# A change to a kernel

A Trainium2 kernel in raw Bass. Each change is traced through the code before it is run; then its result is given, and at the end why.

## The inputs

From the reference program:

~~~python
D_MODEL = 1024
BATCH = 1
SEQ = 128
DEPTH = 2
DEC_BATCH = 1
DEC_SEQ = 256
PAST_LEN = 128
GRID_W = 64
N_EVEN = (DEPTH + 1) // 2
N_ODD = DEPTH // 2
EPS = 1e-6
GLA_HEADS = 4
GLA_DK = 64
GLA_DV = 128
GLA_LOWRANK = 16
GLA_GATE_TEMP = 16.0
GLA_CHUNK = 64
ATT_HEADS = 8
ATT_KV_HEADS = 2
ATT_GROUP = ATT_HEADS // ATT_KV_HEADS
ATT_HD = 64
WINDOW = 128
ATT_BLOCK = 128
ROPE_BASE = 10000.0
ROPE_AXIS_DIMS = ATT_HD // 2
NEG = -1e30
IN_WIDTHS = (GLA_HEADS * GLA_DK, GLA_HEADS * GLA_DK, GLA_HEADS * GLA_DV, GLA_HEADS * GLA_DV,
             ATT_HEADS * ATT_HD, ATT_KV_HEADS * ATT_HD, ATT_KV_HEADS * ATT_HD, 2 * GLA_LOWRANK)
IN_WIDTH = sum(IN_WIDTHS)
IN_SPLITS = tuple(int(v) for v in np.cumsum(IN_WIDTHS)[:-1])
MIX_WIDTH = GLA_HEADS * GLA_DV + ATT_HEADS * ATT_HD
RWKV_HEAD = 64
RWKV_HEADS = D_MODEL // RWKV_HEAD
W_LORA = 64
A_LORA = 64
G_LORA = 128
RWKV_LN_EPS = 64e-5
N_GROUPS = 4
EXP_PER_GROUP = 4
N_EXPERTS = N_GROUPS * EXP_PER_GROUP
TOP_K = 2
~~~

The reference program's inputs, by name, type and shape:

~~~text
x_prompt: float32 [1, 128, 1024]
x_sample: float32 [1, 256, 1024]
c: float32 [1, 1024]
cache_attn_k: float32 [1, 1, 128, 2, 64]
cache_attn_v: float32 [1, 1, 128, 2, 64]
state_gla: float32 [1, 1, 2, 4, 64, 128]
state_rwkv: float32 [1, 1, 2, 16, 64, 64]
c_ctx: float32 [1024]
ada_w: float32 [2, 1024, 6144]
ada_b: float32 [2, 6144]
norm_mix: float32 [2, 1024]
norm_ffn: float32 [2, 1024]
norm_out: float32 [1024]
ev_w_in: float32 [1, 1024, 2336]
ev_w_out: float32 [1, 1024, 1024]
gla_dec_w: float32 [1, 2, 16, 256]
gla_dec_b: float32 [1, 2, 256]
gla_norm: float32 [1, 128]
att_sink: float32 [1, 8]
rw_mu: float32 [1, 6, 1024]
rw_wr: float32 [1, 1024, 1024]
rw_wk: float32 [1, 1024, 1024]
rw_wv: float32 [1, 1024, 1024]
rw_wo: float32 [1, 1024, 1024]
rw_w0: float32 [1, 2, 1024]
rw_w1: float32 [1, 2, 1024, 64]
rw_w2: float32 [1, 2, 64, 1024]
rw_a0: float32 [1, 2, 1024]
rw_a1: float32 [1, 2, 1024, 64]
rw_a2: float32 [1, 2, 64, 1024]
rw_g1: float32 [1, 1024, 128]
rw_g2: float32 [1, 128, 1024]
rw_kk: float32 [1, 1024]
rw_ka: float32 [1, 1024]
rw_rk: float32 [1, 16, 64]
rw_lnx_w: float32 [1, 1024]
rw_lnx_b: float32 [1, 1024]
moe_w_grp: float32 [2, 1024, 4]
moe_b_grp: float32 [2, 4]
moe_w_exp: float32 [2, 1024, 16]
moe_b_exp: float32 [2, 16]
moe_w_gate: float32 [2, 16, 1024, 512]
moe_w_up: float32 [2, 16, 1024, 512]
moe_w_down: float32 [2, 16, 512, 1024]
~~~

## The kernel

This version passes the check below. Parts that the changes do not touch are left out, as marked.

~~~python
from contextlib import ExitStack
import numpy as np
import concourse.bass as bass
from concourse import mybir
F32 = mybir.dt.float32
I32 = mybir.dt.int32
U32 = mybir.dt.uint32
ALU = mybir.AluOpType
ACT = mybir.ActivationFunctionType
AX = mybir.AxisListType.X
P = 128
D = 1024
KC = D // P
# ... lines 14 to 19 left out
HD = 64
CH = 64
NCH = T // CH
# ... lines 23 to 27 left out
CAP = 96
# ... lines 29 to 31 left out
SLOTS = 2 * T
# ... lines 33 to 64 left out
LEVELS = (1, 2, 4, 8, 16, 32)
C_ID = 0
C_ONES = C_ID + P
C_HEADS = C_ONES + P
C_INCL = C_HEADS + P
C_STRICT = C_INCL + 2 * CH
C_LEV = C_STRICT + 2 * CH
# ... lines 72 to 126 left out
    for half in (0, 32):
# ... lines 128 to 139 left out
    def __init__(self, eng, sem, past=None):
        self.eng, self.sem, self.past, self.n, self.at = eng, sem, past, 0, 0
# ... lines 142 to 144 left out
    def inc(self, ins):
        ins.then_inc(self.sem, 1)
        self.n += 1
    def wait(self):
        self.eng.wait_ge(self.sem, self.at + self.n)
        if self.past is not None:
            self.eng.sem_inc(self.past, 1)
    def enter(self, i, per):
        self.start, self.per = self.n, per
        self.at = i * per
# ... lines 155 to 157 left out
        self.at = 0
def build(nc, xT, cst, rcst, vec, sinkr, ckT, cv, zgla, zrwkv, wrt, brt, dec2, wa2, wstream,
          yT, kT_out, vT_out, gla_out, rwkv_out):
    ctx = ExitStack()
    def sb(name, words):
        return ctx.enter_context(nc.sbuf_tensor(name, [P, words], F32))
    def sem(name):
        return ctx.enter_context(nc.semaphore(name))
    def lent(name):
        return nc.alloc_semaphore(name=name)
    with ctx:
# ... lines 169 to 171 left out
        C = sb("consts", C_N)
# ... lines 173 to 177 left out
        ps = ctx.enter_context(nc.psum_tensor("ps", [P, 8 * 512], F32))
# ... lines 179 to 182 left out
        ident = C[:, C_ID:C_ID + P]
        ones = C[:, C_ONES:C_ONES + P]
        heads = C[:, C_HEADS:C_HEADS + P]
        def bank(b, cols=T, at=0):
            return ps[:, b * 512 + at:b * 512 + at + cols]
# ... lines 188 to 223 left out
        def linear(pe, at, chunks, rhs, ready, freed, rhs_wait=None, last_of=2, first=0):
# ... lines 225 to 242 left out
        dve_o, act_o = Order(nc.vector, s_dve), Order(nc.scalar, s_act)
# ... lines 244 to 501 left out
        S = area(at_tmp, 3 * T, b=3, t=T)
# ... lines 503 to 644 left out
        def lanes_at(s):
            return [(a, d, n[s]) for a, (d, n) in enumerate(LANES) if s < len(n)]
        FIRST = (0, 4, 8, 10)
        halves = (slice(0, HD), slice(HD, P))
# ... lines 649 to 902 left out
        def out_block(l, at, src, end, name, done=()):
# ... lines 904 to 941 left out
        def moe_block(l, at, end, squares):
# ... lines 943 to 1021 left out
            rows = nc.dram_tensor(tag + "rows", (SLOTS + CAP + 1, D), F32).ap()
# ... lines 1023 to 1179 left out
            with nc.Block() as block:
# ... lines 1181 to 1188 left out
                def gathered_pe(pe):
# ... lines 1190 to 1196 left out
                    def turn_sorted():
# ... lines 1198 to 1202 left out
                        for g in range(12):
                            b, half = divmod(g, 2)
# ... lines 1205 to 1356 left out
                def gathered_dve(dve):
                    order = Order(dve, s_ord)
# ... lines 1359 to 1513 left out
                def general_dve(dve):
                    order = Order(dve, s_ord)
# ... lines 1516 to 1582 left out
        RT, KT, VT, GG = (area(take(KC * T), KC * T, k=KC, t=T) for _ in range(4))
# ... lines 1584 to 1596 left out
        AR = area(take(2 * U2), 2 * U2, d=2, n=NCH, x=2, i=CH)
        KB = area(take(2 * U2), 2 * U2, d=2, n=NCH, g=2, i=CH)
        assert a_[0] == KC * T
        ATF, PF, ODF = (area(take(U2), U2) for _ in range(3))
        AB, BK = (area(take(2 * U2), 2 * U2, g=2, d=2, n=NCH, i=CH) for _ in range(2))
        OS = area(take(U2), U2, x=2 * NCH, i=CH)
# ... lines 1603 to 1605 left out
        KK, KK2, KKB = (area(take(T), T) for _ in range(3))
        ZF = area(take(2 * HD), 2 * HD, d=2, v=HD)
        E = area(take(2 * NCH * (CH + 1)), 2 * NCH * (CH + 1), d=2, n=NCH, i=CH + 1)
        EW = area(take(4 * NCH), 4 * NCH, b=2, d=2, n=NCH)
        SBM = area(take(2 * CH), 2 * CH, d=2, i=CH)
        NLM = area(take(2 * 32), 2 * 32, d=2, j=32)
# ... lines 1612 to 1620 left out
        AF, DTF, SF, M1F = (spare_ring(U2) for _ in range(4))
        KBE = spare_ring(2 * U2).rearrange("p (x i) -> p x i", i=P)
        DC, DTC = (SF[:, x * T:x * T + T].rearrange("p (d n j) -> p d n j", d=2, j=32) for x in range(2))
        RM = spare_ring(2 * U2).rearrange("p (g d n i) -> p g d n i", g=2, d=2, i=CH)
        RH = spare_ring(4 * HD).rearrange("p (a v) -> p a v", a=4)
        ZV = spare_ring(2 * U2).rearrange("p (g x v) -> p g x v", g=2, v=HD)
        def dt(v):
            return v.rearrange("p (d t) -> p d t", d=2)
        def dn(v):
            return v.rearrange("p (d n i) -> p d n i", d=2, n=NCH)
        def of_pair(v, j):
            return v[:, j, :]
# ... lines 1633 to 1641 left out
        OD = dt(ODF)
        NLEV = len(LEVELS) - 1
        (s_lo, s_sg, s_kd, s_ksq, s_kss, s_kr, s_krr, s_cum, s_ex2, s_op) = (
            sem("rw_" + name) for name in (
# ... lines 1646 to 1655 stand in the diff
        def msk1(at, d):
            return C[:, at + d * CH:at + d * CH + CH].unsqueeze(1).broadcast_to([P, NCH, CH])
# ... lines 1658 to 1665 stand in the diff
            if more < w:
                to.append((more, w, ZF[halves[g]]))
            return to
        def next_state(s, g, a):
            more = len(lanes_at(s + 1))
            return ZV[halves[g], g, FIRST[s + 1] + a] if a < more else ZF[halves[g], a - more]
        def out_pool(pool, b):
            pool.wait_ge(s_rstd, b + 1)
            pool_o(pool.tensor_tensor(OD[:, 0], OD[:, 0], OD[:, 1], ALU.mult))
            pool_o(pool.tensor_scalar(OD[:, 0], OD[:, 0], pair_vec(b, 7), pair_vec(b, 8), ALU.mult, ALU.add))
            pool.wait_ge(s_bon, b + 1)
            pool_o(pool.tensor_tensor(OD[:, 0], OD[:, 0], of_pair(KT, b), ALU.add))
            pool.tensor_tensor(of_pair(OT, b), OD[:, 0], of_pair(GG, b), ALU.mult).then_inc(s_pd, 1)
        def inputs_act(act, j):
            act.activation(KK, of_pair(KT, j), ACT.Copy, scale=pair_vec(j, 4))
            act.activation(KK2, of_pair(KT, j), ACT.Square, scale=pair_vec(j, 4)).then_inc(s_ksq, 1)
        def sigmoids_act(act, j, banks, us):
            for u in us:
                act.wait_ge(s_lo, j * 4 + (u + 1))
                act.activation(dt((LDF, KKAF)[u // 2])[:, u % 2], bank(banks[u]), ACT.Sigmoid,
                               bias=pair_vec(j, u)).then_inc(s_sg, 1)
        def factors_act(act, j):
            act.wait_ge(s_sg, j * 4 + 4)
            act.activation(KDF, KKAF, ACT.Identity, bias=pair_vec(j, 9), scale=pair_vec(j, 5)).then_inc(s_kd, 1)
            act.preload_act_table_set("natural_log_exp_and_others")
        def root_act(act, j, at=SIDE):
            act.wait_ge(s_kss, j + 1)
            act.activation(KK2, bank(at), ACT.Ln, bias=C[:, C_TINY:C_TINY + 1]).then_inc(s_kr, 1)
            act.wait_ge(s_kr, j + 1)
            act.activation(KK2, KK2, ACT.Exp, scale=-0.5).then_inc(s_krr, 1)
        def exps_act(act, j):
            act.wait_ge(s_cum, j + 1)
            for d in range(2):
                act.activation(e_incl(d), dn(BF)[:, d], ACT.Exp, scale=-HALF_DECAY)
            act.activation(LDF, BF, ACT.Exp, scale=HALF_DECAY).then_inc(s_ex2, 1)
# ... lines 1701 to 1713 stand in the diff
            else:
                pool.wait_ge(s_ma, c * 3 + 3)
                pool.wait_ge(s_cc, c + 1)
            for d in range(2):
                pool_o.inc(pool.tensor_tensor(AR[:, d, :, 1, :], e_incl(d), per_chunk(of_pair(RT, j)), ALU.mult))
                pool_o.inc(pool.tensor_tensor(AR[:, d, :, 0, :], e_excl(d), per_chunk(KK), ALU.mult))
                pool_o.inc(pool.tensor_copy(EW[:, j % 2, d], E[:, d, :, CH * (1 - d)]))
            pool_o.wait()
# ... lines 1722 to 1734 stand in the diff
            for d in range(2):
                pool_o.inc(pool.tensor_tensor(KBE[:, NCH * d:NCH * d + NCH], KB[:, d].rearrange("p n g i -> p n (g i)"),
                                              EW[:, j % 2, d].unsqueeze(2).broadcast_to([P, NCH, P]), ALU.mult))
            pool_o.wait()
            pool.sem_inc(s_op2, 1)
        def scan_dve(dve, j, d):
            way = slice(None, None, 1 - 2 * d)
            dve.wait_ge(s_sg, j * 4 + (d + 1))
            ins = dve.tensor_tensor_scan(dt(BF)[:, d, way], C[:, C_KEEP:C_KEEP + T], dt(LDF)[:, d, way], 0.0,
                                         ALU.mult, ALU.add)
            if d:
                ins.then_inc(s_cum, 1)
        def lora_pe(pe, j, u, b):
# ... lines 1748 to 1754 stand in the diff
            MIX = (0, 2, 1, 4, 3, 5)
            @block.gpsimd
            def _(pool):
# ... lines 1758 to 1775 left out
            def _(dve):
# ... lines 1777 to 1782 left out
                for x, mu in enumerate(MIX):
                    if x >= 2:
                        dve.wait_ge(s_pj, done[x])
                    for k in range(KC):
                        if x == 0 and k % 4 == 0:
                            half = slice(k, k + 4)
# ... lines 1789 to 1818 left out
            def _(pe):
# ... lines 1820 to 1848 left out
                pe.wait_ge(s_wa, 16)
                for u in range(4):
                    lora_pe(pe, 0, u, FIRST_BANKS[u])
# ... lines 1852 to 1857 stand in the diff
                values(6)
                values(7)
                pe.wait_ge(s_kr, 1)
# ... lines 1861 to 1864 left out
            def _(act):
# ... lines 1866 to 1874 left out
                for m in range(16):
                    stored(m, (RT, KT)[m // 8][:, m % 8, :], bank(m % 8))
                    if m % 2 == 1:
                        act.sem_inc(w_used, 1)
                stored(16, LH[:, 0, :], bank(0), ACT.Tanh)
                stored(17, LH[:, 1, :], bank(1))
                act.sem_inc(w_used, 1)
# ... lines 1882 to 1889 left out
                for m in range(2, KC):
                    stored(19 + m, VT[:, m, :], bank(m))
                    if m % 2 == 1:
                        act.sem_inc(w_used, 1)
# ... lines 1894 to 1898 left out
                act.sem_inc(w_used, 1)
        (s_si, s_op2, s_ma, s_af, s_raw, s_m1,
         s_cc, s_inv, s_dt, s_ll, s_ls, s_lr, s_mk, s_bo, s_bon, s_rt, s_vr, s_kt, s_bk, s_rh, s_rhs, s_so, s_sv, s_sw, s_st,
         s_zu, s_zd, s_oz, s_ozc, s_out, s_os, s_osum, s_mean, s_cen, s_osq, s_var2, s_vs, s_rstd, s_pd, s_po) = (
            sem("rw_" + name) for name in (
# ... lines 1904 to 1913 left out
        s_po = [s_po, sem("rw_odd_pair_state_out")]
        s_si = [s_si, sem("rw_odd_pair_state_in")]
        with nc.Block() as block:
# ... lines 1917 to 1923 stand in the diff
                    sp.dma_start(rwkv_out[c], ZF).then_inc(s_po[c % 2], 16)
                for b in range(2):
                    sp.wait_ge(s_po[b], 16 * KC // 2)
            def squares_act(act, b):
                act.wait_ge(s_cen, b + 1)
                act.activation(OD[:, 1], OD[:, 0], ACT.Square).then_inc(s_osq, 1)
            def scale_act(act, b):
                act.wait_ge(s_var2, b + 1)
# ... lines 1932 to 1957 stand in the diff
                for x in range(3):
                    act.wait_ge(s_rt, c * 3 + (x + 1))
                    rows = bank(SIDE, 4 * P)[0:HD].rearrange("p (a g k) -> p a g k", g=2, k=HD)
# ... lines 1961 to 1976 stand in the diff
                    w, x = len(ln), FIRST[s]
                    if s:
# ... lines 1979 to 1985 stand in the diff
                        for g in range(2):
                            for a, d, n in ln:
                                last = act.activation(next_state(s, g, a), ZV[halves[g], g, x + a], ACT.Copy,
                                                      scale=EW[halves[g], c % 2, d, n:n + 1])
                        last.then_inc(s_zd, 1)
# ... lines 1991 to 2004 stand in the diff
            def _(pool):
                scaled_pool(pool, 0, None)
                for c in range(KC - 1):
                    prep_pool(pool, c + 1, c - 1 if c else None, c)
                    scaled_pool(pool, c + 1, c)
                out_pool(pool, KC - 2)
                out_pool(pool, KC - 1)
            def mask_dve(dve, c, x, g):
                h = halves[1 - g]
                if (x, g) == (0, 0):
                    dve.wait_ge(s_ma, c * 3 + 3)
                v, at = ((AB, C_STRICT), (RM, C_INCL))[x]
                ins = dve.tensor_tensor(v[h, g], MATS[h, :, :, x, :], msk(at)[h], ALU.mult)
                if (x, g) == (1, 1):
                    ins.then_inc(s_mk, 1)
            def sum_dve(dve, b):
                if b:
                    dve.wait_ge(s_pd, b)
                at = {(d, n): FIRST[s] + a for s in range(4) for a, d, n in lanes_at(s)}
                for n in range(0, NCH, 2):
                    there, back = ((at[d, n], at[d, n + 1]) for d in range(2))
                    one, two = (OS[:, p if q > p else p:(q + 1 if q > p else q - 1 if q else None):q - p]
                                for p, q in (there, back))
                    last = dve.tensor_tensor(per_chunk(OD[:, 0])[:, n:n + 2], one, two, ALU.add)
                last.then_inc(s_osum, 1)
            def centre_dve(dve, b):
# ... lines 2031 to 2126 stand in the diff
                pe.wait_ge(s_bon, b + 1)
                pe.wait_ge(s_osum, b + 1)
                pe.matmul(bank(SIDE), heads, OD[:, 0], start=True, stop=True).then_inc(s_mean, 1)
# ... lines 2130 to 2269 stand in the diff
        moe_block(1, AT_MOE1, N_TILES, squares1)
        s_yk, s_yp = sem("last_rows_ready"), sem("last_rows_normalised")
        with nc.Block() as block:
            BY_VECTOR = 6
# ... lines 2274 to 2283 left out
            def _(act):
# ... lines 2285 to 2287 left out
                act_o.wait()
# ... lines 2289 to 2350 left out
    for l, at in ((0, AT_MOE0), (1, AT_MOE1)):
# ... lines 2352 to 2383 left out
~~~

## The check

Each version is built for the chip and then run in the instruction-level simulator with its race detector on. The run must end, and the outputs must be finite and agree with the reference within bounds. A version can fail by a data race, a semaphore race, a deadlock, NaN or inf, wrong values, a read of memory that it has not written, or a refusal by the build. The simulator fills memory that was never written with NaN and refuses most reads of bytes that still belong to an earlier tile.

## Change 1, to the kernel above

~~~diff
--- before.py
+++ after.py
@@ -1646,10 +1646,12 @@
                 "lora_products_ready", "lora_sigmoids_ready", "key_factors_ready", "kk_squares_ready",
                 "kk_square_sums_ready", "kk_logs_ready", "kk_scale_ready", "log_decay_summed", "decay_exps_ready",
                 "operands_ready"))
+        s_kkb, s_zc = sem("rw_bonus_factors_ready"), sem("rw_zero_states_ready")
         pool_o = Order(nc.gpsimd, s_pool)
         NINV, NLL = 2 * (NLEV + 1), 2 * NLEV
-        LEFT_BANKS, RIGHT_BANKS, SIDE = (3, 7), (4, 5), 6
-        LORA_BANKS, FIRST_BANKS, FIRST_SIDE = (4, 5, 7, SIDE), (3, 4, 5, 6), 0
+        LEFT_BANKS, RIGHT_BANKS, SIDE = (4, 5), (4, 5), 6
+        STATE_BANK, SOLVED_BANK = 3, 7
+        LORA_BANKS, FIRST_BANKS, FIRST_SIDE = (3, 7, 3, 7), (3, 4, 5, 6), 0
         MATS = ps[:, 0:2 * U2].rearrange("p (d n x i) -> p d n x i", d=2, n=NCH, x=2)
         def msk(at):
             return C[:, at:at + 2 * CH].rearrange("p (d i) -> p d i", d=2).unsqueeze(2).broadcast_to([P, 2, NCH, CH])
@@ -1658,8 +1660,8 @@
         halves = (slice(0, HD), slice(HD, P))
         chunks = [(d, n) for d in range(2) for n in range(NCH)]
         by_d = (chunks[:NCH], chunks[NCH:])
-        def lanes_of(b, w, h):
-            return bank(b, w * HD)[h].rearrange("p (a v) -> p a v", v=HD)
+        def lanes_of(b, w, h, at=0):
+            return bank(b, w * HD, at)[h].rearrange("p (a v) -> p a v", v=HD)
         def next_states(s, g):
             w, more = len(lanes_at(s)), len(lanes_at(s + 1))
             to = [(0, more, ZV[halves[g], g, FIRST[s + 1]:FIRST[s + 1] + more])]
@@ -1701,13 +1703,11 @@
         def prep_pool(pool, j, b, c):
             k_ = of_pair(KT, j)
             kb, kkb = (v.unsqueeze(1).broadcast_to([P, 2, T]) for v in (k_, KK))
+            pool.wait_ge(s_krr, j + 1)
+            pool_o(pool.tensor_tensor(KK, KK, KK2, ALU.mult))
             pool.wait_ge(s_kd, j + 1)
             pool_o.inc(pool.tensor_tensor(dt(KDF), dt(KDF), kb, ALU.mult))
-            pool.wait_ge(s_krr, j + 1)
-            pool_o(pool.tensor_tensor(KK, KK, KK2, ALU.mult))
             pool_o.inc(pool.tensor_tensor(dt(KKAF), dt(KKAF), kkb, ALU.mult))
-            if b is not None:
-                out_pool(pool, b)
             pool.wait_ge(s_ex2, j + 1)
             if c is None:
                 pool.wait_ge(s_xm, 6)
@@ -1722,13 +1722,16 @@
             for g, h in enumerate(halves):
                 pool_o.inc(pool.tensor_tensor(KB[h, :, :, g, :], dn(KKAF)[h], dn(LDF)[h], ALU.mult))
                 pool_o.inc(pool.tensor_tensor(KB[h, :, :, 1 - g, :], dn(KDF)[h], dn(LDF)[h], ALU.mult))
-                pool_o.wait()
+            pool_o.wait()
+            pool.sem_inc(s_op, 1)
+            if b is not None:
+                out_pool(pool, b)
             if c is not None:
                 pool.wait_ge(s_bo, c + 1)
             pool_o(pool.tensor_tensor(KKB, dt(KDF)[:, 0], dt(KDF)[:, 1], ALU.add))
             pool_o(pool.tensor_scalar(KKB, KKB, pair_vec(j, 6), None, ALU.mult))
             pool_o(pool.tensor_tensor(KKB, KKB, of_pair(RT, j), ALU.mult))
-            pool.sem_inc(s_op, 1)
+            pool.sem_inc(s_kkb, 1)
         def scaled_pool(pool, j, c):
             if c is not None:
                 pool.wait_ge(s_kt, c * 3 + 3)
@@ -1748,7 +1751,6 @@
             g, d = u // 2, u % 2
             pe.matmul(bank(b), WA2[halves[d], g, j], LH[halves[d], g], start=True, stop=True).then_inc(s_lo, 1)
         def norm_pe(pe, j, at=SIDE):
-            pe.wait_ge(s_sg, j * 4 + 4)
             pe.wait_ge(s_ksq, j + 1)
             pe.matmul(bank(at), heads, KK2, start=True, stop=True).then_inc(s_kss, 1)
         with nc.Block() as block:
@@ -1852,6 +1854,7 @@
                 values(2)
                 pe.wait_ge(s_sg, 1)
                 values(3)
+                pe.wait_ge(s_sg, 4)
                 norm_pe(pe, 0, FIRST_SIDE)
                 values(4)
                 values(5)
@@ -1917,7 +1920,8 @@
             @block.sync
             def _(sp):
                 for c in range(KC):
-                    sp.wait_ge(s_af, c + 1)
+                    if c:
+                        sp.wait_ge(s_out, c * 4)
                     for g, h in enumerate(halves):
                         sp.dma_start(ZV[h, g, 0:2], zrwkv[c][h]).then_inc(s_si[c % 2], 16)
                     sp.wait_ge(s_zu, c * 3 + 2)
@@ -1932,26 +1936,22 @@
                 act.activation(OD[:, 1], bank(SIDE), ACT.Ln, bias=LNE, scale=1.0 / HD).then_inc(s_vs, 1)
                 act.wait_ge(s_vs, b + 1)
                 act.activation(OD[:, 1], OD[:, 1], ACT.Exp, scale=-0.5).then_inc(s_rstd, 1)
-            def matrices_act(act, c, j, b):
-                act.wait_ge(s_op, c + 1)
-                if j is not None:
-                    inputs_act(act, j)
-                    act.preload_act_table_set("sigmoid_and_others")
+            def raw_act(act, c):
                 act.wait_ge(s_af, c + 1)
                 act.activation(dn(ATF), MATS[:, :, :, 0, :], ACT.Copy).then_inc(s_raw, 1)
-                if j is not None:
-                    sigmoids_act(act, j, LORA_BANKS, (0, 1, 2))
+            def inverse_act(act, c, j, b):
+                for g, h in enumerate(halves):
+                    act.activation(AB[h, g], AR[h, :, :, 0, :], ACT.Copy)
+                    last = act.activation(RM[h, g], AR[h, :, :, 1, :], ACT.Copy)
+                    if g == 0 and j is not None:
+                        sigmoids_act(act, j, LORA_BANKS, (0, 1))
+                last.then_inc(s_cc, 1)
                 if b is not None:
                     squares_act(act, b)
                 if j is not None:
-                    sigmoids_act(act, j, LORA_BANKS, (3,))
+                    sigmoids_act(act, j, LORA_BANKS, (2, 3))
+                    act.wait_ge(s_kkb, c + 1)
                     factors_act(act, j)
-                for g, h in enumerate(halves):
-                    act.activation(AB[h, g], AR[h, :, :, 0, :], ACT.Copy)
-                    last = act.activation(RM[h, g], AR[h, :, :, 1, :], ACT.Copy)
-                last.then_inc(s_cc, 1)
-                if j is not None:
-                    root_act(act, j)
                     exps_act(act, j)
                 if b is not None:
                     scale_act(act, b)
@@ -1961,16 +1961,16 @@
                     for g in range(2):
                         last = act.activation(ZV[halves[1 - g], g, 4 * x:4 * x + 4], rows[:, :, g, :], ACT.Copy)
                     last.then_inc(s_vr, 1)
-                for x in range(3):
-                    act.wait_ge(s_kt, c * 3 + (x + 1))
-                    act.activation(BK.rearrange("p g d n i -> p g (d n) i")[:, :, 4 * x:4 * x + 4],
-                                   bank(x, 4 * P).rearrange("p (m g k) -> p g m k", g=2, k=HD), ACT.Copy).then_inc(s_bk, 1)
                 act.wait_ge(s_inv, c * NINV + NINV - 2)
                 for q in range(4):
                     rows, at = slice(32 * q, 32 * q + 32), 32 * (q % 2)
                     last = act.activation(dn(DTF)[rows, :, :, at:at + 32], DTC[rows], ACT.Copy)
                 last.then_inc(s_dt, 1)
-            def steps_act(act, c):
+                for x in range(3):
+                    act.wait_ge(s_kt, c * 3 + (x + 1))
+                    act.activation(BK.rearrange("p g d n i -> p g (d n) i")[:, :, 4 * x:4 * x + 4],
+                                   bank(x, 4 * P).rearrange("p (m g k) -> p g m k", g=2, k=HD), ACT.Copy).then_inc(s_bk, 1)
+            def steps_act(act, c, nx, j):
                 h = halves[0]
                 for s in range(4):
                     ln = lanes_at(s)
@@ -1979,7 +1979,7 @@
                         act.wait_ge(s_zu, c * 3 + s)
                     if s == 0:
                         act.wait_ge(s_si[c % 2], c // 2 * 32 + 32)
-                        act.wait_ge(s_af, c + 1)
+                        act.wait_ge(s_zc, c + 1)
                     if s == 1 and c:
                         act.wait_ge(s_po[(c - 1) % 2], (c + 1) // 2 * 16)
                     if s < 3:
@@ -1991,14 +1991,28 @@
                     act.wait_ge(s_so, c * 4 + (s + 1))
                     if s < 3:
                         act.wait_ge(s_zd, c * 3 + (s + 1))
-                    act.activation(ZV[h, 0, x:x + w], lanes_of(1, w, h), ACT.Copy, scale=-1.0).then_inc(s_sw, 1)
+                    act.activation(ZV[h, 0, x:x + w], lanes_of(SOLVED_BANK, w, h), ACT.Copy, scale=-1.0).then_inc(s_sw, 1)
                     act.wait_ge(s_oz, c * 4 + (s + 1))
-                    act.activation(OS[:, x:x + w], lanes_of(2, w, slice(0, P)), ACT.Copy).then_inc(s_ozc, 1)
+                    act.activation(OS[:, x:x + w], lanes_of(SOLVED_BANK, w, slice(0, P), 256), ACT.Copy).then_inc(s_ozc, 1)
+                    if s == 1 and j is not None:
+                        act.wait_ge(s_op, j)
+                        inputs_act(act, j)
+                    if s == 2 and j is not None:
+                        root_act(act, j)
+                if nx is not None:
+                    raw_act(act, nx)
+                if j is not None:
+                    act.preload_act_table_set("sigmoid_and_others")
             @block.scalar
             def _(act):
+                act.wait_ge(s_op, 1)
+                inputs_act(act, 1)
+                raw_act(act, 0)
+                root_act(act, 1)
+                act.preload_act_table_set("sigmoid_and_others")
                 for c in range(KC):
-                    matrices_act(act, c, c + 1 if c + 1 < KC else None, c - 1 if c else None)
-                    steps_act(act, c)
+                    inverse_act(act, c, c + 1 if c + 1 < KC else None, c - 1 if c else None)
+                    steps_act(act, c, c + 1 if c + 1 < KC else None, c + 2 if c + 2 < KC else None)
                 squares_act(act, KC - 1)
                 scale_act(act, KC - 1)
             @block.gpsimd
@@ -2031,96 +2045,126 @@
                 dve.wait_ge(s_mean, b + 1)
                 dve.scalar_tensor_tensor(out=OD[:, 0], in0=bank(SIDE), scalar=-1.0 / HD, in1=OD[:, 0],
                                          op0=ALU.mult, op1=ALU.add).then_inc(s_cen, 1)
-            def matrices_dve(dve, c, j, b):
+            def blocks_dve(dve, c, d):
+                if d == 0:
+                    dve.wait_ge(s_ma, c * 3 + 1)
+                block = dve.tensor_tensor(dn(AF)[:, d], MATS[:, d, :, 0, :],
+                                          SBM[:, d].unsqueeze(1).broadcast_to([P, NCH, CH]), ALU.mult)
+                if d == 0:
+                    dve_o.inc(block)
+                else:
+                    dve_o(block)
+                    dve.sem_inc(s_af, 1)
+            def first_sums_dve(dve, c, d):
+                v = dn(AF)[:, d]
+                if d == 0 and c:
+                    dve.wait_ge(s_dt, c)
+                dve_o(dve.tensor_tensor(DTC[:, d], v[:, :, 0:32], v[:, :, 32:64], ALU.add))
+                dve_o(dve.tensor_tensor(DTC[:, d], DTC[:, d], NLM[:, d].unsqueeze(1).broadcast_to([P, NCH, 32]), ALU.mult))
+            def first_level_dve(dve, d):
                 i32 = C[:, C_I32:C_I32 + 32].unsqueeze(1).broadcast_to([P, NCH, 32])
-                def split(v):
-                    return v.rearrange("p n (b j) -> p n b j", b=2)
-                def twice(v):
-                    return v.unsqueeze(2).broadcast_to([P, NCH, 2, 32])
-                def first_level(d):
-                    v = dn(AF)[:, d]
-                    dve_o(dve.tensor_tensor(DTC[:, d], v[:, :, 0:32], v[:, :, 32:64], ALU.add))
-                    dve_o(dve.tensor_tensor(DTC[:, d], DTC[:, d], NLM[:, d].unsqueeze(1).broadcast_to([P, NCH, 32]), ALU.mult))
-                    dve_o(dve.tensor_tensor(DTC[:, d], DTC[:, d], i32, ALU.add))
-                    dve.transpose(DC[:, d].rearrange("p n j -> p (n j)"),
-                                  DTC[:, d].rearrange("p n j -> p (n j)")).then_inc(s_inv, 1)
-                if b is not None:
-                    sum_dve(dve, b)
-                for g, h in enumerate(halves):
-                    dve_o.inc(dve.memset(ZV[h, g, 2:4], 0.0))
-                dve.wait_ge(s_ma, c * 3 + 1)
-                for d in range(2):
-                    dve_o.inc(dve.tensor_tensor(dn(AF)[:, d], MATS[:, d, :, 0, :],
-                                                SBM[:, d].unsqueeze(1).broadcast_to([P, NCH, CH]), ALU.mult))
-                dve_o.wait()
-                dve.sem_inc(s_af, 1)
-                first_level(0)
-                if b is not None:
-                    centre_dve(dve, b)
-                first_level(1)
-                dve.wait_ge(s_raw, c + 1)
-                dve.tensor_tensor(dn(M1F), MATS[:, :, :, 1, :], msk(C_INCL), ALU.mult).then_inc(s_m1, 1)
+                dve_o(dve.tensor_tensor(DTC[:, d], DTC[:, d], i32, ALU.add))
+                dve.transpose(DC[:, d].rearrange("p n j -> p (n j)"),
+                              DTC[:, d].rearrange("p n j -> p (n j)")).then_inc(s_inv, 1)
+            def left_dve(dve, c, n, d):
+                dve.wait_ge(s_ll, c * NLL + (2 * n - 1 + d))
+                p_ = bank(LEFT_BANKS[d], NCH * 32).rearrange("p (n j) -> p n j", j=32)
+                if n == NLEV:
+                    dve.tensor_copy(dn(PF)[:, d, :, 0:32], p_).then_inc(s_ls, 1)
+                    return
+                mask = msk1(C_LEV + 2 * (n - 1) * CH, d)
+                dve.tensor_tensor(dn(PF)[:, d].rearrange("p n (b j) -> p n b j", b=2),
+                                  p_.unsqueeze(2).broadcast_to([P, NCH, 2, 32]),
+                                  mask.rearrange("p n (b j) -> p n b j", b=2), ALU.mult).then_inc(s_ls, 1)
+            def right_dve(dve, c, n, d):
+                dve.wait_ge(s_lr, c * NLL + (2 * n - 1 + d))
+                if n == NLEV:
+                    for g in range(2):
+                        rows, at = slice(HD * g + 32 * d, HD * g + 32 * d + 32), 32 * (1 - d)
+                        last = dve.tensor_scalar(
+                            dn(DTF)[rows, d, :, at:at + 32],
+                            bank(RIGHT_BANKS[d], NCH * 32)[rows].rearrange("p (n j) -> p n j", j=32),
+                            -1.0, None, ALU.mult)
+                    last.then_inc(s_inv, 1)
+                    return
+                dtc, dc = (v[:, d].rearrange("p n j -> p (n j)") for v in (DTC, DC))
+                dve_o(dve.tensor_tensor(dtc, dtc, bank(RIGHT_BANKS[d], NCH * 32), ALU.subtract))
+                dve.transpose(dc, dtc).then_inc(s_inv, 1)
+            def inverse_dve(dve, c, j, b):
                 for n in range(1, NLEV + 1):
-                    for d in range(2):
-                        dve.wait_ge(s_ll, c * NLL + (2 * n - 1 + d))
-                        mask = msk1(C_LEV + 2 * (n - 1) * CH, d)
-                        if n < NLEV:
-                            p_ = bank(LEFT_BANKS[d], NCH * 32).rearrange("p (n j) -> p n j", j=32)
-                            dve.tensor_tensor(split(dn(PF)[:, d]), twice(p_), split(mask), ALU.mult).then_inc(s_ls, 1)
-                        else:
-                            p_ = bank(LEFT_BANKS[d], NCH * 32).rearrange("p (n j) -> p n j", j=32)
-                            dve.tensor_copy(dn(PF)[:, d, :, 0:32], p_).then_inc(s_ls, 1)
-                    if n == 1 and j is not None:
+                    left_dve(dve, c, n, 0)
+                    left_dve(dve, c, n, 1)
+                    if n == 1:
+                        if b is not None:
+                            sum_dve(dve, b)
+                        for g, h in enumerate(halves):
+                            dve_o.inc(dve.memset(ZV[h, g, 2:4], 0.0))
+                        dve_o.wait()
+                        dve.sem_inc(s_zc, 1)
+                    if n == 2 and j is not None:
                         scan_dve(dve, j, 0)
-                    if n in (2, 3):
-                        mask_dve(dve, c, n - 2, 0)
-                    for d in range(2):
-                        dve.wait_ge(s_lr, c * NLL + (2 * n - 1 + d))
-                        if n == NLEV:
-                            for g in range(2):
-                                rows, at = slice(HD * g + 32 * d, HD * g + 32 * d + 32), 32 * (1 - d)
-                                last = dve.tensor_scalar(
-                                    dn(DTF)[rows, d, :, at:at + 32],
-                                    bank(RIGHT_BANKS[d], NCH * 32)[rows].rearrange("p (n j) -> p n j", j=32),
-                                    -1.0, None, ALU.mult)
-                            last.then_inc(s_inv, 1)
-                            continue
-                        dtc, dc = (v[:, d].rearrange("p n j -> p (n j)") for v in (DTC, DC))
-                        dve_o(dve.tensor_tensor(dtc, dtc, bank(RIGHT_BANKS[d], NCH * 32), ALU.subtract))
-                        dve.transpose(dc, dtc).then_inc(s_inv, 1)
-                    if n == 1 and j is not None:
+                    if n in (3, 4):
+                        mask_dve(dve, c, n - 3, 0)
+                    right_dve(dve, c, n, 0)
+                    right_dve(dve, c, n, 1)
+                    if n == 1:
+                        dve.wait_ge(s_raw, c + 1)
+                        dve.tensor_tensor(dn(M1F), MATS[:, :, :, 1, :], msk(C_INCL), ALU.mult).then_inc(s_m1, 1)
+                        if b is not None:
+                            centre_dve(dve, b)
+                    if n == 2 and j is not None:
                         scan_dve(dve, j, 1)
-                    if n in (2, 3):
-                        mask_dve(dve, c, n - 2, 1)
-            def steps_dve(dve, c):
+                    if n in (3, 4):
+                        mask_dve(dve, c, n - 3, 1)
+            def steps_dve(dve, c, nx):
                 h = halves[1]
                 for s in range(4):
                     w, x = len(lanes_at(s)), FIRST[s]
                     dve.wait_ge(s_rh, c * 4 + (s + 1))
-                    dve.tensor_copy(RH[:, 0:w], lanes_of(0, w, slice(0, P))).then_inc(s_rhs, 1)
+                    dve.tensor_copy(RH[:, 0:w], lanes_of(STATE_BANK, w, slice(0, P))).then_inc(s_rhs, 1)
                     if s == 0:
                         dve.wait_ge(s_bo, c + 1)
                         dve.tensor_tensor(of_pair(KT, c), bank(SIDE), of_pair(VT, c), ALU.mult).then_inc(s_bon, 1)
+                    if nx is not None:
+                        if s == 2:
+                            blocks_dve(dve, nx, 1)
+                        if s == 3:
+                            first_sums_dve(dve, nx, 1)
                     dve.wait_ge(s_so, c * 4 + (s + 1))
                     if s < 3:
                         dve.wait_ge(s_zd, c * 3 + (s + 1))
-                    dve.tensor_scalar(ZV[h, 1, x:x + w], lanes_of(1, w, h), -1.0, None, ALU.mult).then_inc(s_sv, 1)
+                    dve.tensor_scalar(ZV[h, 1, x:x + w], lanes_of(SOLVED_BANK, w, h), -1.0, None, ALU.mult).then_inc(s_sv, 1)
+                    if nx is not None:
+                        if s == 2:
+                            first_sums_dve(dve, nx, 0)
+                        if s == 3:
+                            first_level_dve(dve, 1)
                     if s < 3:
                         dve.wait_ge(s_st, c * 3 + (s + 1))
                         for g in range(2):
                             for a, b, new in next_states(s, g):
-                                last = dve.tensor_tensor(new, new, lanes_of(3, w, halves[g])[:, a:b], ALU.add)
+                                last = dve.tensor_tensor(new, new, lanes_of(STATE_BANK, w, halves[g])[:, a:b], ALU.add)
                         last.then_inc(s_zu, 1)
                     dve.wait_ge(s_out, c * 4 + (s + 1))
                     dve.wait_ge(s_ozc, c * 4 + (s + 1))
-                    dve_o(dve.tensor_tensor(OS[:, x:x + w], OS[:, x:x + w], lanes_of(7, w, slice(0, P)), ALU.add))
+                    dve_o(dve.tensor_tensor(OS[:, x:x + w], OS[:, x:x + w], lanes_of(SOLVED_BANK, w, slice(0, P)), ALU.add))
                     dve.sem_inc(s_os, 1)
+                    if nx is not None:
+                        if s == 1:
+                            blocks_dve(dve, nx, 0)
+                        if s == 2:
+                            first_level_dve(dve, 0)
             @block.vector
             def _(dve):
                 dve_o.inc(dve.memset(DTF, 0.0))
+                for d in range(2):
+                    blocks_dve(dve, 0, d)
+                for d in range(2):
+                    first_sums_dve(dve, 0, d)
+                    first_level_dve(dve, d)
                 for c in range(KC):
-                    matrices_dve(dve, c, c + 1 if c + 1 < KC else None, c - 1 if c else None)
-                    steps_dve(dve, c)
+                    inverse_dve(dve, c, c + 1 if c + 1 < KC else None, c - 1 if c else None)
+                    steps_dve(dve, c, c + 1 if c + 1 < KC else None)
                 sum_dve(dve, KC - 1)
                 centre_dve(dve, KC - 1)
             def mean_pe(pe, b):
@@ -2130,140 +2174,173 @@
             def squares_pe(pe, b):
                 pe.wait_ge(s_osq, b + 1)
                 pe.matmul(bank(SIDE), heads, OD[:, 1], start=True, stop=True).then_inc(s_var2, 1)
-            def side_pe(pe, at, c, j, b):
-                if at == (1, 0) and j is not None:
+            def own_pe(pe, c, y0, y1):
+                for y in range(y0, y1):
+                    d, n = chunks[y]
+                    for g, h in enumerate(halves):
+                        mm = pe.matmul(ps[h, y * P:y * P + P], KB[h, d, n, g], AR[h, d, n], start=True, stop=True)
+                if y1 == 2 * NCH:
+                    mm.then_inc(s_ma, 1)
+            def crossed_pe(pe, c, half):
+                for d, n in by_d[half]:
+                    x = (d * NCH + n) * P
+                    for g, h in enumerate(halves):
+                        mm = pe.matmul(ps[halves[1 - g], x:x + P], KB[h, d, n, 1 - g], AR[h, d, n], start=True, stop=True)
+                mm.then_inc(s_ma, 1)
+            def value_rows_pe(pe, c, x):
+                order = [n for s in range(4) for a, d, n in lanes_at(s)]
+                for y in range(4):
+                    n = order[4 * x + y]
+                    mm = pe.transpose(bank(SIDE, P, P * y)[0:HD], of_pair(VT, c)[:, CH * n:CH * n + CH], ident)
+                mm.then_inc(s_rt, 1)
+            def operand_rows_pe(pe, c, x):
+                for y in range(4):
+                    mm = pe.transpose(bank(x, P, P * y), KBE[:, 4 * x + y], ident)
+                mm.then_inc(s_kt, 1)
+            def each(pe, o, left, right, d):
+                for n in range(NCH):
+                    for h in halves:
+                        mm = pe.matmul(bank(o, 32, 32 * n)[h], dn(left)[h, d, n], right[h, d, n], start=True, stop=True)
+                return mm
+            def left_pe(pe, c, n, d):
+                pe.wait_ge(s_inv, c * NINV + (2 * n - 1 + d))
+                if n < NLEV:
+                    mm = each(pe, LEFT_BANKS[d], AF, DC, d)
+                else:
+                    for m in range(NCH):
+                        for g in range(2):
+                            k, i = HD * g + 32 * d, HD * g + 32 * (1 - d)
+                            mm = pe.matmul(bank(LEFT_BANKS[d], 32, 32 * m)[i:i + 32],
+                                           dn(ATF)[k:k + 32, d, m, 32 * (1 - d):32 * (1 - d) + 32],
+                                           DC[k:k + 32, d, m], start=True, stop=True)
+                mm.then_inc(s_ll, 1)
+            def right_pe(pe, c, n, d):
+                pe.wait_ge(s_ls, c * NLL + (2 * n - 1 + d))
+                if n < NLEV:
+                    mm = each(pe, RIGHT_BANKS[d], PF, DTC, d)
+                else:
+                    for m in range(NCH):
+                        for g in range(2):
+                            k, i = HD * g + 32 * d, HD * g + 32 * (1 - d)
+                            mm = pe.matmul(bank(RIGHT_BANKS[d], 32, 32 * m)[k:k + 32], dn(PF)[i:i + 32, d, m, 0:32],
+                                           DTC[i:i + 32, d, m], start=True, stop=True)
+                mm.then_inc(s_lr, 1)
+            def inverse_pe(pe, c, j, b):
+                if j is not None:
                     if b is not None:
-                        pe.wait_ge(s_cen, b + 1)
-                    lora_pe(pe, j, 3, LORA_BANKS[3])
-                if at in ((1, 2), (2, 1)):
-                    if at == (1, 2):
-                        pe.wait_ge(s_m1, c + 1)
-                    for d, n in by_d[int(at == (2, 1))]:
-                        x = (d * NCH + n) * P
-                        for g, h in enumerate(halves):
-                            mm = pe.matmul(ps[halves[1 - g], x:x + P], KB[h, d, n, 1 - g], AR[h, d, n], start=True, stop=True)
-                    mm.then_inc(s_ma, 1)
-                if at == (1, 3) and j is not None:
-                    norm_pe(pe, j)
-                if at == (2, 3) and b is not None:
+                        pe.wait_ge(s_os, b * 4 + 4)
+                    lora_pe(pe, j, 0, LORA_BANKS[0])
+                    lora_pe(pe, j, 1, LORA_BANKS[1])
+                right_pe(pe, c, 1, 0)
+                right_pe(pe, c, 1, 1)
+                if b is not None:
                     if j is not None:
                         pe.wait_ge(s_kr, j + 1)
+                    mean_pe(pe, b)
+                left_pe(pe, c, 2, 0)
+                pe.wait_ge(s_m1, c + 1)
+                crossed_pe(pe, c, 0)
+                left_pe(pe, c, 2, 1)
+                crossed_pe(pe, c, 1)
+                right_pe(pe, c, 2, 0)
+                if j is not None:
+                    pe.wait_ge(s_sg, j * 4 + 2)
+                    lora_pe(pe, j, 2, LORA_BANKS[2])
+                    lora_pe(pe, j, 3, LORA_BANKS[3])
+                right_pe(pe, c, 2, 1)
+                left_pe(pe, c, 3, 0)
+                if b is not None:
                     squares_pe(pe, b)
-                if at in ((3, 0), (3, 2), (4, 0)):
-                    x = ((3, 0), (3, 2), (4, 0)).index(at)
-                    if x:
-                        pe.wait_ge(s_vr, c * 3 + x)
-                    elif b is not None:
-                        pe.wait_ge(s_vs, b + 1)
-                    else:
-                        pe.wait_ge(s_kr, j + 1)
-                    order = [n for s in range(4) for a, d, n in lanes_at(s)]
-                    for y in range(4):
-                        n = order[4 * x + y]
-                        mm = pe.transpose(bank(SIDE, P, P * y)[0:HD], of_pair(VT, c)[:, CH * n:CH * n + CH], ident)
-                    mm.then_inc(s_rt, 1)
-                if at in ((4, 1), (4, 2), (4, 3)):
-                    x = at[1] - 1
-                    if x == 0:
-                        pe.wait_ge(s_mk, c + 1)
-                        pe.wait_ge(s_op2, c + 1)
-                    for y in range(4):
-                        mm = pe.transpose(bank(x, P, P * y), KBE[:, 4 * x + y], ident)
-                    mm.then_inc(s_kt, 1)
-                if at == (5, 1):
-                    pe.wait_ge(s_vr, c * 3 + 3)
-                    pe.matmul(bank(SIDE), heads, KKB, start=True, stop=True).then_inc(s_bo, 1)
-            def matrices_pe(pe, c, j, b):
-                def each(o, left, right, d):
-                    for n in range(NCH):
-                        for h in halves:
-                            mm = pe.matmul(bank(o, 32, 32 * n)[h], dn(left)[h, d, n], right[h, d, n], start=True, stop=True)
-                    return mm
-                pe.wait_ge(s_op, c + 1)
-                for y, (d, n) in enumerate(chunks):
-                    if y == 8 and b is not None:
-                        pe.wait_ge(s_ozc, b * 4 + 4)
-                    for g, h in enumerate(halves):
-                        mm = pe.matmul(ps[h, y * P:y * P + P], KB[h, d, n, g], AR[h, d, n], start=True, stop=True)
-                mm.then_inc(s_ma, 1)
+                left_pe(pe, c, 3, 1)
+                right_pe(pe, c, 3, 0)
+                right_pe(pe, c, 3, 1)
                 if b is not None:
-                    mean_pe(pe, b)
-                if j is not None:
-                    if b is None:
-                        pe.wait_ge(s_kr, 1)
-                    for u in range(3):
-                        lora_pe(pe, j, u, LORA_BANKS[u])
-                for n in range(1, NLEV + 1):
-                    for d in range(2):
-                        pe.wait_ge(s_inv, c * NINV + (2 * n - 1 + d))
-                        if n == 1 and d == 1 and j is not None:
-                            pe.wait_ge(s_sg, j * 4 + 3)
-                        if n < NLEV:
-                            mm = each(LEFT_BANKS[d], AF, DC, d)
-                        else:
-                            for m in range(NCH):
-                                for g in range(2):
-                                    k, i = HD * g + 32 * d, HD * g + 32 * (1 - d)
-                                    mm = pe.matmul(bank(LEFT_BANKS[d], 32, 32 * m)[i:i + 32],
-                                                   dn(ATF)[k:k + 32, d, m, 32 * (1 - d):32 * (1 - d) + 32],
-                                                   DC[k:k + 32, d, m], start=True, stop=True)
-                        mm.then_inc(s_ll, 1)
-                        side_pe(pe, (n, d), c, j, b)
-                    for d in range(2):
-                        pe.wait_ge(s_ls, c * NLL + (2 * n - 1 + d))
-                        if n == 1 and d == 0 and j is not None:
-                            pe.wait_ge(s_sg, j * 4 + 2)
-                        if n < NLEV:
-                            mm = each(RIGHT_BANKS[d], PF, DTC, d)
-                        else:
-                            for m in range(NCH):
-                                for g in range(2):
-                                    k, i = HD * g + 32 * d, HD * g + 32 * (1 - d)
-                                    mm = pe.matmul(bank(RIGHT_BANKS[d], 32, 32 * m)[k:k + 32], dn(PF)[i:i + 32, d, m, 0:32],
-                                                   DTC[i:i + 32, d, m], start=True, stop=True)
-                        mm.then_inc(s_lr, 1)
-                        side_pe(pe, (n, 2 + d), c, j, b)
-            def steps_pe(pe, c):
+                    pe.wait_ge(s_vs, b + 1)
+                else:
+                    pe.wait_ge(s_kr, j + 1)
+                left_pe(pe, c, 4, 0)
+                value_rows_pe(pe, c, 0)
+                left_pe(pe, c, 4, 1)
+                right_pe(pe, c, 4, 0)
+                pe.wait_ge(s_vr, c * 3 + 1)
+                value_rows_pe(pe, c, 1)
+                right_pe(pe, c, 4, 1)
+                left_pe(pe, c, 5, 0)
+                pe.wait_ge(s_vr, c * 3 + 2)
+                value_rows_pe(pe, c, 2)
+                left_pe(pe, c, 5, 1)
+                pe.wait_ge(s_mk, c + 1)
+                pe.wait_ge(s_op2, c + 1)
+                operand_rows_pe(pe, c, 0)
+                right_pe(pe, c, 5, 0)
+                operand_rows_pe(pe, c, 1)
+                right_pe(pe, c, 5, 1)
+                operand_rows_pe(pe, c, 2)
+                pe.wait_ge(s_vr, c * 3 + 3)
+                pe.wait_ge(s_kkb, c + 1)
+                pe.matmul(bank(SIDE), heads, KKB, start=True, stop=True).then_inc(s_bo, 1)
+            def steps_pe(pe, c, nx, j):
                 pe.wait_ge(s_si[c % 2], c // 2 * 32 + 32)
+                pe.wait_ge(s_zc, c + 1)
                 pe.wait_ge(s_cc, c + 1)
-                pe.wait_ge(s_vr, c * 3 + 3)
-                pe.wait_ge(s_bk, c * 3 + 3)
+                if nx is not None:
+                    pe.wait_ge(s_sg, nx * 4 + 4)
                 dT, m1 = dn(DTF), dn(M1F)
                 for s in range(4):
-                    ln = [(g, h, FIRST[s] + a, a, d, n) for g, h in enumerate(halves) for a, d, n in lanes_at(s)]
+                    ln = [(g, h, FIRST[s] + a, a, d, n) for a, d, n in lanes_at(s) for g, h in enumerate(halves)]
                     if s:
                         pe.wait_ge(s_zu, c * 3 + s)
                     for g, h, x, a, d, n in ln:
-                        mm = pe.matmul(bank(0, HD, HD * a)[h], AB[:, g, d, n], ZV[:, g, x], start=True, stop=True)
+                        mm = pe.matmul(bank(STATE_BANK, HD, HD * a)[h], AB[:, g, d, n], ZV[:, g, x], start=True, stop=True)
                     mm.then_inc(s_rh, 1)
                     if s:
-                        pe.wait_ge(s_ozc, c * 4 + s)
+                        pe.wait_ge(s_os, c * 4 + s)
                     for g, h, x, a, d, n in ln:
-                        mm = pe.matmul(bank(2, CH, CH * a)[h], ZV[:, g, x], RM[:, g, d, n], start=True, stop=True)
+                        mm = pe.matmul(bank(SOLVED_BANK, CH, 256 + CH * a)[h], ZV[:, g, x], RM[:, g, d, n], start=True, stop=True)
                     mm.then_inc(s_oz, 1)
                     if s == 0:
                         pe.wait_ge(s_inv, c * NINV + NINV)
                         pe.wait_ge(s_dt, c + 1)
                     pe.wait_ge(s_rhs, c * 4 + (s + 1))
                     for g, h, x, a, d, n in ln:
-                        mm = pe.matmul(bank(1, HD, HD * a)[h], dT[h, d, n], RH[h, a], start=True, stop=True)
+                        mm = pe.matmul(bank(SOLVED_BANK, HD, HD * a)[h], dT[h, d, n], RH[h, a], start=True, stop=True)
                     mm.then_inc(s_so, 1)
+                    if nx is not None:
+                        if s == 1:
+                            own_pe(pe, nx, NCH, 2 * NCH)
+                        if s == 3:
+                            left_pe(pe, nx, 1, 0)
+                    if s == 2 and j is not None:
+                        pe.wait_ge(s_bon, c + 1)
+                        norm_pe(pe, j)
                     pe.wait_ge(s_sv, c * 4 + (s + 1))
                     pe.wait_ge(s_sw, c * 4 + (s + 1))
+                    if s == 0:
+                        pe.wait_ge(s_bk, c * 3 + 3)
                     if s < 3:
                         for g, h, x, a, d, n in ln:
-                            mm = pe.matmul(bank(3, HD, HD * a)[h], BK[:, g, d, n], ZV[:, g, x], start=True, stop=True)
+                            mm = pe.matmul(bank(STATE_BANK, HD, HD * a)[h], BK[:, g, d, n], ZV[:, g, x], start=True, stop=True)
                         mm.then_inc(s_st, 1)
-                    if s:
-                        pe.wait_ge(s_os, c * 4 + s)
+                    pe.wait_ge(s_ozc, c * 4 + (s + 1))
                     for g, h, x, a, d, n in ln:
-                        mm = pe.matmul(bank(7, CH, CH * a)[h], ZV[h, g, x], m1[h, d, n], start=True, stop=True)
+                        mm = pe.matmul(bank(SOLVED_BANK, CH, CH * a)[h], ZV[h, g, x], m1[h, d, n], start=True, stop=True)
                     mm.then_inc(s_out, 1)
+                    if nx is not None:
+                        if s == 0:
+                            pe.wait_ge(s_op, nx + 1)
+                            own_pe(pe, nx, 0, NCH)
+                        if s == 3:
+                            left_pe(pe, nx, 1, 1)
             @block.tensor
             def _(pe):
+                pe.wait_ge(s_op, 1)
+                own_pe(pe, 0, 0, 2 * NCH)
+                norm_pe(pe, 1)
+                left_pe(pe, 0, 1, 0)
+                left_pe(pe, 0, 1, 1)
                 for c in range(KC):
-                    matrices_pe(pe, c, c + 1 if c + 1 < KC else None, c - 1 if c else None)
-                    steps_pe(pe, c)
+                    inverse_pe(pe, c, c + 1 if c + 1 < KC else None, c - 1 if c else None)
+                    steps_pe(pe, c, c + 1 if c + 1 < KC else None, c + 2 if c + 2 < KC else None)
                 mean_pe(pe, KC - 1)
                 squares_pe(pe, KC - 1)
         squares1 = out_block(1, AT_WO, OT, AT_MOE1 + RING, "mixer1_out")
~~~

### Trace

**Step 1. Hunks in order.**
- Adds semaphores `s_kkb` and `s_zc`. `LEFT_BANKS` and `RIGHT_BANKS` both become (4, 5). `STATE_BANK` = 3, `SOLVED_BANK` = 7, and the lora banks become 3, 7, 3, 7.
- `lanes_of` gains a column offset.
- `prep_pool` normalises KK first, signals `s_op` before `out_pool`, and signals KKB separately.
- `norm_pe` drops its `s_sg` wait. The first Block regains it as `pe.wait_ge(s_sg, 4)`.
- The state DMA waits on `s_out` instead of `s_af`.
- ACT is split into `raw_act`, `inverse_act` and `steps_act`. `inputs_act` and `root_act` for pair c+2 move into the steps of pair c.
- DVE is split into blocks, first sums, first level, left, right and inverse. Work for the next pair moves into the steps.
- - PE is split likewise, with `own_pe` and the level 1 `left_pe` of the next pair inside the steps. Solved values, incoming-state output and final output all go to bank 7.

**Step 2. Sizes.** T = 128 + 256 = 384, so NCH = 6 and there are 12 chunks. `FIRST = (0, 4, 8, 10)` gives widths 4, 4, 2, 2. MATS covers 12 * 128 = 1536 columns, which is banks 0 to 2. In bank 7, `bank(SOLVED_BANK, HD, HD * a)` takes columns 0..255 and `256 + CH * a` takes 256..511. Both fit in the 512 columns.

**Step 3. Are the lora banks free?** For c = 1, PE waits `s_os >= 0*4+4`, so DVE has finished its bank 7 and bank 3 reads of pair 0. Products 0 and 1 go to banks 3 and 7. Products 2 and 3 follow `pe.wait_ge(s_sg, j * 4 + 2)`. `steps_pe` waits `s_sg, nx * 4 + 4` before using either bank. For c = 7 there is no lora. The last DVE reads of pair 6 reach PE through `s_osum`, which `mean_pe` waits for. These banks are clear.

**Step 4. Shared left and right banks.** `right_pe` writes bank 4 after `s_ls`, signalled by the DVE read of the left product. The next `left_pe` follows `s_inv`, signalled by the transpose after the right product is read. Level 5 keeps the same chain. No collision arises.

**Step 5. Early own blocks, c = 0, nx = 1.** `own_pe` at s = 0 overwrites part of banks 0 to 2. Prior readers are the masks (`s_mk, 1`) and the ACT copies to BK (`s_bk, 3`), and PE has waited for both. The operands come from `s_op >= 2`. The second half at s = 1 raises `s_ma` to 4, and `blocks_dve(1, 0)` waits for 1*3+1 = 4. `raw_act` waits `s_af >= 2`, and the inclusive mask waits `s_raw`. `crossed_pe` waits `s_m1`. The chain is closed.

**Step 6. Inverse buffers across pairs.** `first_sums_dve(1, 0)` rewrites DTC after `s_dt >= 1`, the ACT diagonal copy. PE's last reads of DTC, DC, PF and ATF are behind `s_ll` and `s_lr`, which DVE has consumed. AF d = 1 is written at s = 2 and its sums come at s = 3, while d = 0 sums come at s = 2 after its block. `left_pe(nx, 1, 0)` waits `s_inv` = 11 with NINV = 10, and `first_level_dve(0)` provides that. M1F is rewritten after DVE has waited for the last `s_out`.

**Step 7. KK, KK2 and the factors.** At c = 0, s = 1, ACT waits `s_op >= 2` before `inputs_act(act, 2)`. That signal follows `prep_pool(1)` reading KK for AR. `norm_pe(2)` waits `s_bon` before using bank 6. `root_act(2)` runs at s = 2, and preparation 2 waits `s_krr >= 3`. KDF is rewritten in `factors_act` only after `act.wait_ge(s_kkb, c + 1)`. LDF and KKAF are rewritten only after `s_op` of their reader, reached through `s_ma` and `s_af`.

**Step 8. Does a wait cycle form?** In a middle trip c = 3, `prep_pool(4)` signals `s_op = 5` before waiting for `s_rstd` of pair 2, so PE's early own blocks do not depend on that normalisation. ACT's `s_kkb >= 4` comes from `prep_pool(3)`, which needs `s_bo >= 3`, from the preceding inverse. `sum_dve(2)` waits `s_pd >= 2`, from `out_pool(1)` in `prep_pool(3)`. PE sends `mean_pe` after `s_osum`, and squares after `s_osq`. The second scan needs only `s_sg` up to 2, so `s_cum` arrives before ACT reaches `exps_act`. No cycle appears.

**Step 9. ZV.** For c > 0 the DMA waits `s_out >= c*4`. The last reads of slots 0 and 1 are done by then. The zero memset of 2:4 also follows the last `s_out` on DVE. PE and ACT wait `s_zc` as well as `s_si`. The value rows use `halves[1 - g]`, other partitions. Order holds.

**Step 10. Bank 7 inside one step, PE against readers.** The incoming-state output waits `s_os` from the previous step. The solve writes columns 0..255 and signals `s_so`. Both readers wait for it. The final output waits `s_sv`, `s_sw` and `s_ozc`, and DVE's addition waits `s_out`. So each PE write is ordered against ACT and DVE.

**Step 11. Bank 7, ACT against DVE.** After `s_so`, DVE executes `dve.tensor_scalar(ZV[h, 1, x:x + w], lanes_of(SOLVED_BANK, w, h), ...)` with h = partitions 64..127. ACT executes its partition 0..63 copy, in different quadrants. ACT then waits only `s_oz` and runs `act.activation(OS[:, x:x + w], lanes_of(SOLVED_BANK, w, slice(0, P), 256), ...)`, which reads all 128 partitions of bank 7.

Does anything order that copy against DVE's read? `s_oz` was raised by PE before `s_so`. `s_zd` is ACT's own increment. `s_sv` is awaited only by PE. In the other direction, DVE waits `s_ozc` only after its `tensor_scalar`. At c = 0, s = 0, both become ready at `s_so = 1` and nothing orders them. The same holds in every step of every pair. At s = 2 DVE also has `blocks_dve(nx, 1)` ahead of its read, which pushes it later, towards ACT's second copy.

The Trainium skill's PSUM page says collisions are per bank and 32-partition quadrant, with reads by ScalarE and VectorE included, even at disjoint columns. Here quadrants 2 and 3 of bank 7 are shared. The former code used bank 1 for the solve and bank 2 for this output, so the pair was apart. Merging them into `SOLVED_BANK` creates the conflict.

**Step 12. Other ACT and DVE pairs.** MATS reads are ordered by `s_af` and `s_raw`. Bank 6 passes from centre to squares through `s_cen` and `s_osq`. Bank 3 is read only by DVE in the steps. None repeats the problem.

**Step 13. Weighing.** Values, counts and progress all appear sound. The one unordered pair is the DVE solved read against the ACT output copy in bank 7, first met in step 0 of pair 0. Its bytes are disjoint and both are reads, so a detector that looks only at writes or at real time overlap could miss it. The forecast is a PSUM bank conflict reported as a data race.

Verdict before the run: it fails with a data race (chance of passing: 35 in 100).

### Result

The version failed with a data race.

~~~text
PsumBankConflict: PSUM bank conflict (core 0): Activation READ(ps) and the earlier DVE READ(ps) both use PSUM bank 7, partitions 64-95, and nothing orders them: the earlier instruction is DVE instruction #683 and engine Activation is only synchronized with DVE instructions through #681.
Prior Instruction I-6591 : DVE TensorScalarPtr wait:S[rw_state_decayed]>=1 out=[dt.float32@ring_set+793600:[[12288, 64], [1, 256]]] in=[dt.float32@ps_set+265728:[[4096, 64], [1, 256]], -1] op0=AluOpType.mult reverse0=False op1=AluOpType.bypass reverse1=False apply_transpose=False is_tensor_scalar_addr=False is_scalar_tensor_tensor=False is_tensor_tensor_scan=False negate_second_output=False  update:S[rw_solved_stored_by_dve]++1
Current Instruction I-5448 : ACT Activation wait:S[rw_step_out_of_state_ready]>=1 out=[dt.float32@arena_set+8448:[[30880, 128], [1, 256]]] in=[dt.float32@ps_set+3840:[[4096, 128], [1, 256]], 0, 1, 0] func=ActivationFunctionType.Copy  update:S[rw_step_out_of_state_stored]++1
Prior Instruction Traceback:
  File
~~~

## Trying a fix

Step 11 found it: the message's earlier DVE read is the `tensor_scalar` on `halves[1]`; its Activation is the `OS` copy, meeting in bank 7, partitions 64-95. A repair must order the pair while keeping `SOLVED_BANK`; `s_sv`, raised by that read, already says so to PE.

~~~diff
--- before.py
+++ after.py
@@ -1993,4 +1993,5 @@
                         act.wait_ge(s_zd, c * 3 + (s + 1))
                     act.activation(ZV[h, 0, x:x + w], lanes_of(SOLVED_BANK, w, h), ACT.Copy, scale=-1.0).then_inc(s_sw, 1)
+                    act.wait_ge(s_sv, c * 4 + (s + 1))
                     act.wait_ge(s_oz, c * 4 + (s + 1))
                     act.activation(OS[:, x:x + w], lanes_of(SOLVED_BANK, w, slice(0, P), 256), ACT.Copy).then_inc(s_ozc, 1)
~~~

The copy now follows the DVE read in every step, and `s_ozc` already orders the later DVE addition after the copy. The read needs only `s_so` and ACT's earlier `s_zd`, so no cycle forms. `s_sv` has one increment per step, all from DVE in order, so the count is exact. The remaining risk is a fault that this stop in step 0 hid, in later pairs or left-out lines. Chance of passing: 85 in 100.

The patched version passed the check.

The pass confirms that the added `s_sv` wait cures the fault and that nothing else shows in this check; the patched version was not run on a chip. It makes ACT's output copy, and what ACT does after it, wait for DVE's solved read; the rest of the change stays. The forecast's "needs only `s_so` and ACT's earlier `s_zd`" is false: that read also follows `s_rh`, in step 0 `s_bo`, and in step 3 no `s_zd`.

## Why change 1 failed

The Trainium skill's PSUM page supplies the deciding rule: two engines may not touch one bank and 32-partition quadrant unordered, even for two reads of disjoint columns. The page measured ScalarE read against VectorE read raising the error, mostly with wrong data, so a chip whose reads overlap would be harmed (this kernel: not run). Before the change, separate banks 1 and 2 protected these reads.

The trace in hindsight. The verdict was right, and by the true cause. Step 11 decided it by finding no semaphore from DVE's solved read to ACT's output copy.

Step 6 is false where it says "`s_inv` = 11 with NINV = 10": NLEV is 5, so NINV = 2 * (5 + 1) = 12 and `left_pe(nx, 1, 0)` waits for 13. NLL is the 10. The ordering it argued is unaffected. Step 11's "both become ready at `s_so = 1`" is incomplete: DVE's read also needs `s_zd` >= 1, as the message prints, and ACT's copy follows its own solved copy. Step 8's "needs only `s_sg` up to 2, so `s_cum` arrives before ACT reaches `exps_act`" is too strong: on DVE the second scan also stands behind the second level's `s_lr` waits, and nothing makes `s_cum` arrive first; ACT waits for it in `exps_act`.

Step 2 rests on left-out definitions of T and LANES; the message's 256 columns agree with width 4. The result settles step 13's doubt: the checker does report two reads of disjoint columns. The patched version's pass bears out step 12, as far as this check goes.

To carry over. When a change packs two PSUM results into different columns of one bank, check every pair of accesses by two different engines among TensorE, ScalarE and VectorE to one bank and 32-partition quadrant, ScalarE reads against VectorE reads included, for semaphores that order them.
